# A change to a kernel

A Trainium2 kernel in raw Bass. Each change is traced through the code before it is run; then its result is given, and at the end why.

## The inputs

From the reference program:

~~~python
D_MODEL = 1024
BATCH = 1
SEQ = 256
DEPTH = 2
D_MIX = D_MODEL
CONV_W = D_MIX // 4
CONV_K = 31
POOL_W = D_MIX // 4
POOL_WINDOWS = (2, 4, 8, 16)
POOL_G = 4
POOL_GW = POOL_W // POOL_G
HEAD_DIM = 64
ATTN_W = D_MIX // 2
N_HEADS = ATTN_W // HEAD_DIM
IDX_HEADS = 4
IDX_DIM = 64
TOPK_MAX = 256
Q_BLOCK = 128
ROPE_THETA = 10000.0
PLE_DIM = 256
EPS = 1e-6
SPLITS = (CONV_W, CONV_W, CONV_W,
          POOL_W, POOL_W,
          ATTN_W, ATTN_W, ATTN_W, ATTN_W,
          IDX_HEADS * IDX_DIM, IDX_DIM, IDX_HEADS)
D_IN = 3 * CONV_W + 2 * POOL_W + 4 * ATTN_W + IDX_HEADS * IDX_DIM + IDX_DIM + IDX_HEADS
CTX_LEN = 256
GRID_W = 64
NEG_INF = -1e30
GLA_HEADS = 6
GLA_DK = 32
GLA_DV = 64
GLA_LOWRANK = 16
GLA_TAU = 16.0
GLA_CHUNK = 16
ROPE_BASE = 10000.0
SC_WIDTH = 256
SC_GROUPS = 4
NA_HEADS = 6
NA_DH = 64
NA_WIN_ROWS = 8
NA_WIN_COLS = 16
FFN_DIM = 2816
GLA_QK = GLA_HEADS * GLA_DK
GLA_V = GLA_HEADS * GLA_DV
NA_W = NA_HEADS * NA_DH
_drawn_inputs = setup_inputs
def setup_inputs(seed=0):
    out = dict(first_inputs(seed))
    for name, value in second_inputs(seed + 1).items():
        if name != "x":
            out[name + "_2"] = value
    return out
def setup_inputs(seed=0):
    import zlib
    import numpy as np
    out = dict(_drawn_inputs(seed))
    spreads = {}
    factors = {'conv_dw_b': 4.73,
     'conv_ln_b': 8.0,
     'conv_pw_b': 5.814,
     'pool_b': 6.271,
     'gla_wg2_fw_2': 2.916,
     'gla_bg_fw_2': 8.0,
     'gla_wg2_bw_2': 2.872,
     'gla_bg_bw_2': 8.0,
     'gla_norm_g_2': 6.386,
     'sc_conv_b_2': 8.0,
     'na_rpb_2': 64.0,
     'ffn_conv_b_2': 7.119,
     'norm_ffn_g_2': 2.962}
    for name, (base, spread) in spreads.items():
        noise = np.random.default_rng([zlib.crc32(name.encode()), seed]).standard_normal(out[name].shape)
        drawn = base * np.exp(spread * noise) if base else spread * noise
        out[name] = __import__('jax').numpy.asarray(drawn.astype(out[name].dtype))
    for name, factor in factors.items():
        out[name] = (out[name] * factor).astype(out[name].dtype)
    return out
~~~

## The kernel

This version passes the check below. Parts that the changes do not touch are left out, as marked.

~~~python
from contextlib import ExitStack
import numpy as np
import concourse.bass as bass
from concourse import mybir
F32 = mybir.dt.float32
F32R = mybir.dt.float32r
ALU = mybir.AluOpType
ACT = mybir.ActivationFunctionType
AX_X = mybir.AxisListType.X
P = 128
T = 256
TC = 512
TT = T // P
NTOK = TC // P
D = 1024
KS = D // P
DEPTH = 2
UNIT = 1024
# ... lines 19 to 46 left out
GH, GDK, GDV = 6, 32, 64
NAH = 6
FFN = 2816
FT = FFN // P
CH = 32
# ... lines 52 to 55 left out
Z2 = {n: TILES2.index(n) for n in TILES2}
# ... lines 57 to 60 left out
def param_columns():
    cols, at = {}, 0
    def add(name, n):
        nonlocal at
        cols[name] = at
        at += n
# ... lines 67 to 71 left out
    for l in range(DEPTH):
        for name, n in (("nmix", KS), ("nffn", KS), ("bada", 48), ("glag", 1), ("scw", 6), ("scbias", 2),
                        ("fw", 3 * 2 * FT), ("fb", 2 * FT)):
            add(f"{name}{l}", n)
    add("fin2", KS)
    add("cvec", 2 * KS)
    return cols, at
PC, NPC = param_columns()
ROW_U = 4
# ... lines 81 to 106 stand in the diff
            add([UNIT], t >= NATIVE_FROM)
            rows(2 if t in ROWS1 else 0)
        add([UNIT] * (2 + KS + KS))
    for l in range(DEPTH):
        rows(ROW_U if l > 0 else 0)
        add([2 * VW] * 4)
        for i in range(NFIRST):
            add([UNIT])
            rows(2 if l == 0 and i in ROWS2 else 0)
        add([2 * VW] * 4 + [UNIT] * (NZ2 - NFIRST))
        rows(BESIDE_ROWS[l] * ROW_U)
        add([UNIT] * KS)
# ... lines 119 to 134 stand in the diff
    out, at = {}, 0
    for name, n in names:
        out[name] = (at, n)
        at += n
    return out, at
CC, NCC = layout([("ident", P), ("ones", P), ("ones256", P), ("blk", P), ("glrone", 1), ("sel", 10), ("qsc", 1), ("blk2", 2)])
# ... lines 141 to 147 stand in the diff
            if name not in sems:
                sems[name] = ctx.enter_context(nc.semaphore(name))
            return sems[name]
        def sb(stack, name, shape, dt=F32):
            return stack.enter_context(nc.sbuf_tensor(name, shape, dt))
# ... lines 153 to 155 left out
        RAWB = sb(ctx, "RAWB", [P, RAW, UNIT])
        WHI = sb(ctx, "WHI", [P, SPL, UNIT], F32R)
        WLO = sb(ctx, "WLO", [P, SPL, UNIT], F32R)
        CST = sb(ctx, "CST", [P, NCC])
        PRM = sb(ctx, "PRM", [P, NPC])
        MOD = sb(ctx, "MOD", [P, DEPTH, 48, 2])
# ... lines 162 to 169 left out
        def prm_col(name, i=0, n=1):
            a = PC[name] + i
            return PRM[:, a:a + n]
        st = ExitStack()
# ... lines 174 to 219 left out
        st = ExitStack()
# ... lines 221 to 229 left out
        st = ExitStack()
# ... lines 231 to 237 left out
        st = ExitStack()
        SQ2 = sb(st, "SQ2", [P, KS, TC])
        TB2 = sb(st, "TB2", [P, KS, TC])
        st.close()
        st = ExitStack()
        HHI = sb(st, "HHI", [P, FT, TC], F32R)
# ... lines 244 to 249 stand in the diff
            a, n = C1[name]
            return K1[:, a:a + n]
        def c2v(name):
            a, n = C2[name]
            return K2[:, a:a + n]
        def bc(ap, n):
            return ap.unsqueeze(1).broadcast_to([ap.shape[0], n, ap.shape[1]])
        def bl(ap, n):
            return ap.unsqueeze(2).broadcast_to([ap.shape[0], ap.shape[1], n])
# ... lines 259 to 269 left out
        def keys(j, c, nt):
            if j == 0:
                at, w = CH * (c * (c + 1) // 2), CH * (c + 1)
            elif j == 1:
                at, w = 320 + (0, 128, 256, 320)[c], (128, 128, 64, 32)[c]
            else:
                at, w = 672 + c * P, P
            return EK[:, at * nt:(at + w) * nt].rearrange("p (i k) -> p i k", i=nt)
# ... lines 278 to 288 left out
        def state(kind, j, h):
            if j == 2:
                at = 1536 + P * kind + GDV * (h - 4)
            else:
                at = (512 * j if kind < 2 else 1024 + T * j) + T * (kind % 2) + GDV * h
            return SZ[:, at:at + GDV]
# ... lines 295 to 298 left out
            def nth(self, name, k=1):
                self.seen[name] = self.seen.get(name, 0) + k
                return self.seen[name]
# ... lines 302 to 306 left out
        def items2(uc):
            return [(pr, qt, T if own else TC, own) for pr in range(NAH // 2) for own in ((False, True) if uc else (False,))
                    for qt in range(TT)]
        def ends_pair(it, uc=False):
            return it[1] == TT - 1 and it[3] == uc
        SH1, SC1, G1, SH2, SC2, G2 = (KS * i for i in range(6))
        block = ctx.enter_context(nc.Block())
        @block.sync
        def _(sp):
            def load_x(k):
                sp.dma_start(X[:, 2 * k:2 * k + 2, 0:T], xt[:, 2 * k:2 * k + 2, 0:T]).then_inc(S(f"ld_x{k}"), 16)
            load_x(0)
            for u in range(NU):
                if u in (1, 2):
                    load_x(u + u - 1)
                    if u == 1:
# ... lines 323 to 329 stand in the diff
                    else:
                        sp.wait_ge(S("lo_ready"), SPLIT_NO[w] + 1)
                n = UNIT if ORDER[u] < 0 else WIDTHS[ORDER[u]]
                sp.dma_start(RAWB[:, u % RAW, 0:n], ws[u, :, 0:n]).then_inc(S(f"raw{u % RAW}"), 16)
            sp.wait_ge(S("x_new"), KS * (DEPTH + 2))
            sp.dma_start(out, X[:, :, 0:T]).then_inc(S("stored"), 16)
            sp.wait_ge(S("stored"), 16)
        @block.gpsimd
        def _(pool):
# ... lines 339 to 341 left out
            pool.dma_start(CST[:], cc).then_inc(S("ld_cst"), 16)
            pool.dma_start(PRM[:, KS:], prm[:, KS:]).then_inc(S("ld_prm"), 16)
            for l in range(DEPTH):
# ... lines 345 to 348 left out
                pool.dma_start(M1[:], mat1[l]).then_inc(S("ld_p1"), 16)
                pool.dma_start(PIN[:], ptin[l]).then_inc(S("ld_p1"), 16)
                if l == 0:
                    pool.dma_start(K1[:], c1).then_inc(S("ld_c1"), 16)
                    pool.wait_ge(S("ld_prm"), 16)
                nc.gpsimd.tensor_tensor(PB[:], prm_col(f"poolb{l}", 0, 2), prm_col(f"pools{l}", 0, 2), ALU.mult).then_inc(S("pb_ready"), 1)
                pool.wait_ge(S("z_freed"), NZ1 * l + 18)
                if l == 0:
                    pool.dma_start(X[:, :, T:TC], xt[:, :, T:TC]).then_inc(S("ld_ctx"), 16)
# ... lines 358 to 362 left out
            for l in range(DEPTH):
                pool.wait_ge(S("x_split"), me.nth("x_split", KS))
                pool.dma_start(K2[:], c2).then_inc(S("ld_c2"), 16)
                pool.dma_start(WG[:], wgp[l]).then_inc(S("ld_c2"), 16)
# ... lines 367 to 383 left out
                nc.gpsimd.memset(NB[:, :, :, :, T:], 0.0).then_inc(S("nb_zeroed"), 1)
                per_pair = 2 * TT * (2 if l < DEPTH - 1 else 1)
                for pr in range(NAH // 2):
                    if pr >= 2:
# ... lines 388 to 393 stand in the diff
        @block.tensor
        def _(pe):
            me = Side(pe, "pe")
            held, made = {}, {}
# ... lines 398 to 400 left out
            def unit():
                u = me.u
                me.u += 1
                k = SPLIT_NO[u]
                pe.wait_ge(S("lo_ready"), k + 1)
                return WHI[:, k % SPL, :], WLO[:, k % SPL, :]
            def rows(b, s0=0, s1=KS, at=0, tiles=1):
                if s0 == 0 and at == 0 and b in held:
                    pe.wait_ge(*held[b])
                for s in range(s0, s1):
                    u = R_AT[me.r]
                    if s % 2 == 0:
                        pe.wait_ge(S(f"raw{u % RAW}"), 16 * (u // RAW + 1))
                    g = 32 * (s % 4)
                    ins = nc.tensor.matmul(bank[b][g:g + 32, :], CV2[:, s, 8 - 2 * at:40 - 2 * at],
                                           RAWB[:, u % RAW, (s % 2) * 512:(s % 2 + 1) * 512],
                                           start=(s < 4 and at == 0), stop=(s >= 4 and at == tiles - 1))
                    if s % 2 == 1:
                        ins.then_inc(S("row_done"), 1)
                        me.r += 1
            def columns(b, tiles=1):
                pe.wait_ge(S("rows_copied"), me.nth("rows_copied"))
                for j in range(4):
                    ins = nc.tensor.matmul(bank[b][:, 2 * tiles * j:2 * tiles * (j + 1)], ROWS[:, j * P:(j + 1) * P],
                                           cst("sel")[:, 0:2 * tiles], start=True, stop=True)
                ins.then_inc(S("cols_ready"), 1)
                read_by(b, "mod_done")
            def fm(slabs, n, rhs, freed, given=None, given_from=0, order=None, b=None):
# ... lines 429 to 432 left out
                order = list(order or range(slabs))
                for i, s in enumerate(order):
# ... lines 435 to 443 left out
                    if i % 8 == 7 and i != slabs - 1:
                        ins.then_inc(S("unit_done"), 1)
                ins.then_inc(S("unit_done"), 1)
                read_by(b, freed)
            def native(b, freed):
# ... lines 449 to 452 left out
                pe.wait_ge(S(f"raw{u % RAW}"), 16 * (u // RAW + 1))
# ... lines 454 to 456 left out
                ins.then_inc(S("unit_done"), 1)
                read_by(b, freed)
            def fm_side_by_side(tiles, n, rhs, freed, given, order=range(KS), pause=None, between=None):
# ... lines 460 to 466 left out
                for i, s in enumerate(order):
# ... lines 468 to 472 left out
                    for b, (hi, lo) in zip(bs, ws_):
# ... lines 474 to 477 left out
                        if i == KS - 1:
                            ins.then_inc(S("unit_done"), 1)
                for b in bs:
                    read_by(b, freed)
            def tm(tts, w, given=None, between=None, b0=0):
                for u in range(4):
# ... lines 484 to 500 left out
                    ins.then_inc(S("unit_done"), 1)
# ... lines 502 to 505 left out
            def first_values():
                def part(u, units, tokens, given, done):
# ... lines 508 to 523 left out
                    if done:
                        ins.then_inc(S("unit_done"), 1)
                units = {}
# ... lines 527 to 640 left out
            for l in range(DEPTH):
# ... lines 642 to 671 left out
                def index(i):
                    qt, h, b = i // IDXH, i % IDXH, 6 + i % 2
                    nk = P * (qt + 1)
                    if b in held:
                        pe.wait_ge(*held[b])
                    ins = nc.tensor.matmul(bank[b][:, 0:nk], Z[half(h), Z1["qi"] + h // 2, qt * P:(qt + 1) * P],
                                           Z[half(h), Z1["kiwi"], 0:nk], start=True, stop=True)
                    ins.then_inc(S("idx_ready"), 1)
                    read_by(b, "idx_freed")
# ... lines 681 to 769 left out
                def ple():
                    hi, lo = unit()
                    for j in range(4):
# ... lines 773 to 780 left out
                        ins.then_inc(S("unit_done" if j == 3 else "ple_ready"), 1)
# ... lines 782 to 838 left out
            for l in range(DEPTH):
                uc = l < DEPTH - 1
# ... lines 841 to 1045 left out
                def end_of_gated(i):
# ... lines 1047 to 1050 left out
                    h = i - (3 if uc else 1)
                    if 0 <= h < 2 * BESIDE_ROWS[l]:
                        rows(3, 4 * (h % 2), 4 * (h % 2) + 4, h // 2, BESIDE_ROWS[l])
# ... lines 1054 to 1068 left out
                attention(items2(uc), score2, L2, lambda e: (4 + e, 0), pv2, uc, end_of_gated)
                pe.wait_ge(S("y_split"), me.nth("y_split", 5))
                me.from_bank_0()
                for m in range(KS):
                    fm(KS, n, rhs, "wo_freed", "y_split" if m == 0 else None, 5)
                    if m == 1:
                        columns(3, BESIDE_ROWS[l])
                    stats_behind(m, n, SQ2)
                rows(5)
                spread_scales("r_tok", "r_spread", n // P)
                held[4] = (S("t_ready"), me.nth("t_ready", KS))
                fm_side_by_side(AHEAD, n, rhs, "up_freed", "x_split")
# ... lines 1081 to 1091 stand in the diff
            spread_scales("r_tok", "r_spread")
        @block.scalar
        def _(act):
            me = Side(act, "act")
            split = 0
            def A(out, in_, func=ACT.Copy, **kw):
                return nc.scalar.activation(out, in_, func, **kw)
            def split_to(n):
                nonlocal split
                while split < min(n, NW):
# ... lines 1102 to 1105 left out
                    act.wait_ge(S(f"raw{u % RAW}"), 16 * (u // RAW + 1))
                    if k >= SPL:
                        act.wait_ge(S("unit_done"), SPLIT_W[k - SPL] + 1)
                    A(WHI[:, k % SPL, 0:w], RAWB[:, u % RAW, 0:w]).then_inc(S("hi_ready"), 1)
            def rest(n=1):
                for _ in range(n):
                    me.u += 1
                    split_to(me.u + AHEAD)
            def unit(n=1):
                rest(n)
                act.wait_ge(S("unit_done"), me.u)
            def made_values(j, n):
                if j < n - 1:
                    act.wait_ge(S("v_made"), me.nth("v_made"))
                else:
                    act.wait_ge(S("unit_done"), me.u)
            def shift_hi(l, n, shift, rests=()):
                for s in range(KS):
                    if s in rests:
                        rest()
# ... lines 1126 to 1130 left out
            def copy_rows(b, tiles=1):
                me.r += tiles * ROW_U
                act.wait_ge(S("row_done"), me.r)
                if made_rows[0] > 0:
                    act.wait_ge(S("cols_ready"), me.nth("cols_ready"))
                made_rows[0] += 1
                A(ROWS[:], bank[b][:]).then_inc(S("rows_copied"), 1)
# ... lines 1138 to 1141 left out
            def squares(n, sq, s, k):
                A(sq[:, k:k + 2, 0:n], X[:, s:s + 2, 0:n], ACT.Square).then_inc(S("sq_ready"), 1)
            summed = [0]
            def residual(n, units, sq):
                ring = sq.shape[1]
                for m in range(KS + 2):
                    if m < KS:
                        rest(units)
                    if m >= 3 and m % 2 == 1 and m < KS:
                        act.wait_ge(S("wo_freed"), me.nth("wo_freed", 2))
                        if m - 3 >= ring:
                            act.wait_ge(S("sq_used"), 2 * summed[0] + (m - 5) // 2)
                        squares(n, sq, m - 3, min(m - 3, ring - 2))
                    if m >= KS:
                        act.wait_ge(S("wo_freed"), me.nth("wo_freed"))
                        if m == KS and m - 2 >= ring:
                            act.wait_ge(S("sq_used"), 2 * summed[0] + (m - 4) // 2)
                        k = min(KS, ring) - 2 + m - KS
                        A(sq[:, k, 0:n], X[:, m - 2, 0:n], ACT.Square).then_inc(S("sq_ready"), 1)
                summed[0] += 1
                me.tile += KS
            def unscaled_hi(l, s):
                A(NHI[:, s, 0:T], X[:, s, 0:T], ACT.Identity, scale=prm_col(f"norm{l}", s)).then_inc(S("xh_ready"), 1)
# ... lines 1165 to 1168 left out
            def softmax(items, lbuf, ptbuf, stb, scale, done, together, between=None):
                n = len(items)
                for i in range(n + 2):
                    if i < n:
                        k, nk = i % 3, items[i][2]
                        act.wait_ge(S("l_ready"), me.nth("l_ready"))
                        for e in range(2):
                            A(lbuf[:, k, e, 0:nk], lbuf[:, k, e, 0:nk], ACT.Exp, bias=stb[:, k, 1, e:e + 1], scale=scale,
                              accum_out=stb[:, k, 2, e:e + 1]).then_inc(S("e_ready"), 1)
# ... lines 1178 to 1195 left out
            act.dma_start(PRM[:, 0:KS], prm[:, 0:KS]).then_inc(S("ld_gain"), 16)
            act.wait_ge(S("ld_gain"), 16)
            for l in range(DEPTH):
# ... lines 1199 to 1219 left out
                for t in range(TT):
                    made_values(t, TT)
                    A(V1[:, t, :], bank[6 + t][:], ACT.Identity, scale=GR[:, 3, t:t + 1]).then_inc(S("v_freed"), 1)
                if l == 0:
                    act.wait_ge(S("ld_prm"), 16)
                    act.wait_ge(S("cv_zeroed"), 1)
                    A(CV2[:, :, 8:10], prm_col("cvec", 0, 2 * KS).rearrange("p (s c) -> p s c", c=2), ACT.Silu).then_inc(S("c_ready"), 1)
                def attend(k):
# ... lines 1228 to 1235 left out
                    if k < n:
                        s, nk = k % 3, ITEMS1[k][2]
                        act.wait_ge(S("l_ready"), me.nth("l_ready"))
                        for e in range(2):
                            A(L1[:, s, e, 0:nk], L1[:, s, e, 0:nk], ACT.Exp, bias=ST1[:, s, 1, e:e + 1], scale=HD ** -0.5,
                              accum_out=ST1[:, s, 2, e:e + 1]).then_inc(S("e_ready"), 1)
                        act.wait_ge(S("e_ready"), me.nth("e_ready", 2))
                        act.wait_ge(S("r_ready"), me.nth("r_ready"))
                        for e in range(2):
                            A(L1[:, s, e, 0:nk], L1[:, s, e, 0:nk], ACT.Identity, scale=ST1[:, s, 3, e:e + 1]).then_inc(S("p_ready"), 1)
                def beside(t):
# ... lines 1247 to 1264 left out
                for t in range(UNDIVIDED):
                    rest()
                    act.wait_ge(S("zr_ready"), me.nth("zr_ready"))
                    A(Z[:, t, :], Z[:, t, :], ACT.Identity, bias=prm_col(f"bin{l}", t)).then_inc(S("z_freed"), 1)
                    beside(t)
                for t in range(UNDIVIDED, NZ1):
# ... lines 1271 to 1275 left out
                    A(Z[:, t, :], bank[t % 4 if t < ATTEND_FROM - 1 else t % 2][:, 0:T], ACT.Identity,
                      bias=prm_col(f"bin{l}", t)).then_inc(S("z_freed"), 1)
# ... lines 1278 to 1291 left out
                    if INDEX_AT <= t < INDEX_AT + 4:
                        for i in (2 * (t - INDEX_AT), 2 * (t - INDEX_AT) + 1):
# ... lines 1294 to 1297 left out
                            A(RL[:, i % 2, 0:nk], bank[6 + i % 2][:, 0:nk], ACT.Relu, scale=HD ** -0.5).then_inc(S("idx_freed"), 1)
# ... lines 1299 to 1311 left out
                    if t == 22:
                        act.wait_ge(S("pw_ready"), me.nth("pw_ready"))
                        act.wait_ge(S("pb_ready"), l + 1)
                        for m in range(2):
                            ins = A(YP[:, m, :], bank[5][:, m * T:(m + 1) * T], ACT.Identity, bias=PB[:, m:m + 1],
                                    scale=prm_col(f"pools{l}", m))
# ... lines 1318 to 1330 left out
                def ple(u):
                    if u == 0:
                        rest()
                    for j in range(4):
                        if j < 3:
                            act.wait_ge(S("ple_ready"), me.nth("ple_ready"))
                        else:
                            act.wait_ge(S("unit_done"), me.u)
# ... lines 1339 to 1347 left out
                for m in range(2):
                    act.wait_ge(S("pw_ready"), me.nth("pw_ready"))
                    A(CT[:, m, :], bank[6 + m][:, 0:T], ACT.Identity, bias=prm_col(f"pwb{l}", m)).then_inc(S("pw_freed"), 1)
                split_hi(T, CT, 0, "y_ready", range(2))
                for m in range(KS):
                    rest()
                    if m >= 1:
                        act.wait_ge(S("wo_freed"), me.nth("wo_freed"))
                        A(ZH[:, m - 1, :], X[:, m - 1, 0:T]).then_inc(S("xh_ready"), 1)
                act.wait_ge(S("wo_freed"), me.nth("wo_freed"))
                A(ZH[:, KS - 1, :], X[:, KS - 1, 0:T]).then_inc(S("xh_ready"), 1)
                me.tile += KS
                for m in range(KS + 2):
# ... lines 1361 to 1370 left out
                    if l > 0 and m < KS:
                        act.wait_ge(S("tc_ready"), m + 1)
                        A(NHI[:, m, T:TC], TBC[:, m, :], ACT.Identity, bias=MOD[:, 0, SH1 + m, 1:2]).then_inc(S("xh_ready"), 1)
# ... lines 1374 to 1379 left out
            for l in range(DEPTH):
                uc = l < DEPTH - 1
# ... lines 1382 to 1419 left out
                def cross_exponentials():
                    act.wait_ge(S("ref_ready"), me.nth("ref_ready"))
                    act.wait_ge(S("pads_set"), l + 1)
                    for j, d, r in SETS:
                        for q in range(seqs):
                            near, far = q * T + P * (1 - d), q * T + P * d
                            at = 512 + q * T + P * (1 - d) if j == 2 else j * T + q * P
# ... lines 1427 to 1441 left out
                if l == 0:
                    for s in range(KS):
# ... lines 1444 to 1446 left out
                        A(NHI[:, s, 0:T], TB2[:, s, 0:T], ACT.Identity, bias=MOD[:, l, SH1 + s, 0:1]).then_inc(S("xh_ready"), 1)
# ... lines 1448 to 1464 left out
                A(GTA, GTA, ACT.Exp, scale=-1.0).then_inc(S("act_chain"), 1)
# ... lines 1466 to 1468 left out
                for i in range(NFIRST, NZ2):
# ... lines 1470 to 1485 left out
                    if i == 13:
                        act.wait_ge(S("z_freed"), me.nth("z_freed", 13))
                        A(ZB[:, Z2["r"]:Z2["r"] + 3, 0:n], ZB[:, Z2["r"]:Z2["r"] + 3, 0:n], ACT.Silu).then_inc(S("rsilu_ready"), 1)
# ... lines 1489 to 1508 left out
                def done2(it):
                    if ends_pair(it, uc):
# ... lines 1511 to 1516 left out
                softmax(items2(uc), L2, PT2, ST2, 1.0, done2, False, end_of_gated)
                copy_rows(3, BESIDE_ROWS[l])
                act.wait_ge(S("y_split"), me.nth("y_split", KS))
                me.from_bank_0()
                residual(n, 1, SQ2)
                guess(GR[:, 0, 0:n // P], GR[:, 2, 0:n // P], "ms_eps")
                copy_rows(5)
                shift_hi(l, n, SH2)
                act.wait_ge(S("x_split"), me.nth("x_split", KS))
                for p in range(FT + 2):
                    if p < FT:
                        for w in range(2):
                            unit()
                            j = w * FT + p
                            if w == 0 and p >= 3:
# ... lines 1532 to 1542 stand in the diff
                act.wait_ge(S("hid_split"), me.nth("hid_split", 3))
                residual(n, 3, SQF)
            guess(GR[:, 0, 0:TT], GR[:, 2, 0:TT], "ms_eps")
        @block.vector
        def _(dve):
# ... lines 1548 to 1550 left out
            def split_to(n):
                nonlocal split
                while split < min(n, NW):
# ... lines 1554 to 1558 left out
                    V.tensor_tensor(WLO[:, k % SPL, 0:w], RAWB[:, u % RAW, 0:w], WHI[:, k % SPL, 0:w].bitcast(F32),
                                    ALU.subtract).then_inc(S("lo_ready"), 1)
            def rest(n=1):
                for _ in range(n):
                    me.u += 1
                    split_to(me.u + AHEAD)
            def unit(n=1):
                rest(n)
                dve.wait_ge(S("unit_done"), me.u)
# ... lines 1568 to 1576 left out
            def add_squares(m, n, sq):
                if m < KS - 2:
                    return
                at = min(2 * (m - 5), sq.shape[1] - 2)
# ... lines 1581 to 1583 left out
                V.tensor_tensor(sq[:, 0:2, 0:n], sq[:, 0:2, 0:n], sq[:, at:at + 2, 0:n], ALU.add).then_inc(S("sq_used"), 1)
# ... lines 1585 to 1597 left out
            def divide(l, t):
                dve.wait_ge(S("unit_done"), (4 + NZ1 + 2 + 2 * KS) * l + 4 + t + 1)
                V.tensor_tensor(Z[:, t, :], bank[t][:, 0:T], MS1[:, 3, :], ALU.mult).then_inc(S("zr_ready"), 1)
            def unscaled_lo(l, s):
                dve.wait_ge(S("xh_ready"), me.nth("xh_ready"))
                V.scalar_tensor_tensor(NLO[:, s, 0:T], X[:, s, 0:T], prm_col(f"norm{l}", s), NHI[:, s, 0:T].bitcast(F32),
# ... lines 1604 to 1608 left out
            def modulation(b, tiles=1):
                l, first = taken[0] // ROW_TILES, 4 * (taken[0] % ROW_TILES)
                taken[0] += tiles
                dve.wait_ge(S("cols_ready"), me.nth("cols_ready"))
                for i in range(tiles):
                    at = slice(first + 4 * i, first + 4 * i + 4)
                    made = bank[b][:, 0:8 * tiles].rearrange("p (j r c) -> p j r c", j=4, c=2)[:, :, i, :]
# ... lines 1616 to 1621 stand in the diff
                    if i < n:
                        k, nk = i % 3, items[i][2]
                        if i >= 3:
                            dve.wait_ge(S("pt_ready"), me.nth("pt_ready", 1 if together else 2))
                        dve.wait_ge(S("s_ready"), me.nth("s_ready"))
                        for e in range(2):
                            V.tensor_tensor_reduce(out=lbuf[:, k, e, 0:nk], in0=bank[(2 * i + e) % 3][:, 0:nk], in1=bias(items[i], e),
                                                   scale=1.0, scalar=-3.0e38, op0=ALU.add, op1=ALU.max,
                                                   accum_out=stb[:, k, 0, e:e + 1]).then_inc(S("s_freed"), 1)
                        dve.wait_ge(S("s_freed"), me.nth("s_freed", 2))
                        V.tensor_scalar(stb[:, k, 1, :], stb[:, k, 0, :], -scale, None, ALU.mult).then_inc(S("l_ready"), 1)
                        if between is not None:
# ... lines 1634 to 1645 left out
            V.memset(PICK[:, NTOK - 1:NTOK], 1.0 / D).then_inc(S("ones_set"), 1)
            V.memset(PICK2[:], 0.0).then_inc(S("dve_chain"), 1)
            dve.wait_ge(S("dve_chain"), me.nth("dve_chain"))
            V.memset(PICK2[:, :, 2], 1.0 / D)
            V.memset(UP[:, :, 0:CONV_K - 1], 0.0).then_inc(S("dve_chain"), 1)
            dve.wait_ge(S("dve_chain"), me.nth("dve_chain"))
            for l in range(DEPTH):
# ... lines 1653 to 1700 left out
                def index(i):
                    qt, h = i // IDXH, i % IDXH
                    nk = P * (qt + 1)
                    dve.wait_ge(S("idx_freed"), me.nth("idx_freed"))
                    if h == 0:
                        ins = V.tensor_scalar(SC[:, qt, 0:nk], RL[:, i % 2, 0:nk], WI[:, qt, h:h + 1], None, ALU.mult)
                    else:
                        ins = V.scalar_tensor_tensor(SC[:, qt, 0:nk], RL[:, i % 2, 0:nk], WI[:, qt, h:h + 1],
                                                     SC[:, qt, 0:nk], ALU.mult, ALU.add)
                    ins.then_inc(S("rl_used"), 1)
                    dve.wait_ge(S("rl_used"), me.nth("rl_used"))
# ... lines 1712 to 1744 left out
                def attend(k):
                    n = len(ITEMS1)
                    if k < n:
# ... lines 1748 to 1751 left out
                        for e in range(2):
                            V.tensor_tensor_reduce(out=L1[:, s, e, 0:nk], in0=bank[2 + e][:, 0:nk], in1=MB[:, qt, 0:nk],
                                                   scale=1.0, scalar=-3.0e38, op0=ALU.add, op1=ALU.max,
                                                   accum_out=ST1[:, s, 0, e:e + 1]).then_inc(S("s_freed"), 1)
# ... lines 1756 to 1846 left out
                if l > 0:
# ... lines 1848 to 1850 left out
                    V.tensor_tensor(GF[:], GM[:, :, 0], prm_col("fin1", 0, KS), ALU.mult).then_inc(S("gf_made"), 1)
                    dve.wait_ge(S("rc_copied"), 1)
                me.tile += KS
                for m in range(KS):
# ... lines 1855 to 1858 left out
                    V.tensor_tensor(X[:, m, 0:T], X[:, m, 0:T], bank[me.next_tile()][:, 0:T], ALU.add).then_inc(S("wo_freed"), 1)
# ... lines 1860 to 1898 left out
            for s in range(KS + 1):
                if s == 4:
                    rest()
# ... lines 1902 to 1904 left out
                if s >= 1:
                    dve.wait_ge(S("xh_ready"), me.nth("xh_ready"))
                    dve.wait_ge(S("t_ready"), me.nth("t_ready"))
                    V.scalar_tensor_tensor(NLO[:, s - 1, 0:T], TB2[:, s - 1, 0:T], MOD[:, 0, SH1 + s - 1, 0:1],
                                           NHI[:, s - 1, 0:T].bitcast(F32), ALU.add, ALU.subtract).then_inc(S("x_split"), 1)
            for s in range(KS):
                V.scalar_tensor_tensor(X[:, s, 0:T], X[:, s, 0:T], prm_col("fin1", s), bank[4][:, T:TC],
                                       ALU.mult, ALU.mult).then_inc(S("x_new"), 1)
            def modulate(l, n, gain, shift, scale, rests=()):
                V.scalar_tensor_tensor(GM[:], MOD[:, l, scale:scale + KS, :], 1.0, bl(prm_col(gain, 0, KS), 2),
                                       ALU.add, ALU.mult).then_inc(S("dve_chain"), 1)
                dve.wait_ge(S("dve_chain"), me.nth("dve_chain"))
                for s in range(KS + 1):
                    if s in rests:
                        rest()
# ... lines 1920 to 1925 left out
                    if s >= 1:
                        dve.wait_ge(S("xh_ready"), me.nth("xh_ready"))
                        dve.wait_ge(S("t_ready"), me.nth("t_ready"))
                        for c in range(n // T):
                            w = slice(c * T, (c + 1) * T)
# ... lines 1931 to 1939 stand in the diff
                    dve.wait_ge(S("unit_done"), me.u)
                    b = bank[me.next_tile()]
                    for c in range(n // T):
                        w = slice(c * T, (c + 1) * T)
                        ins = V.scalar_tensor_tensor(X[:, m, w], b[:, w], MOD[:, l, gate + m, c:c + 1], X[:, m, w],
                                                     ALU.mult, ALU.add)
                    ins.then_inc(S("wo_freed"), 1)
# ... lines 1947 to 1949 left out
            for l in range(DEPTH):
                uc = l < DEPTH - 1
                n = TC if uc else T
                seqs = 2 if uc else 1
                nt = 2 * seqs
                if uc:
                    rest(2)
                else:
                    stats(TC)
                    modulate(l, TC, f"nmix{l}", SH1, SC1, (2, 5))
                    rest(2)
                    modulation(7)
# ... lines 1962 to 1970 left out
                def short_conv(k):
# ... lines 1972 to 1975 left out
                    V.tensor_scalar(x, a, w[1], prm_col(f"scbias{l}", k), ALU.mult, ALU.add).then_inc(S("dve_chain"), 1)
# ... lines 1977 to 2162 left out
                    me.seen["s_freed"] = 2 * len(ITEMS1) * DEPTH
                softmax(items2(uc), bias2, L2, ST2, 1.0, False, end_of_gated)
                for k in range(3):
                    dve.wait_ge(S("xh_ready"), me.nth("xh_ready"))
# ... lines 2167 to 2184 stand in the diff
                            j = w * FT + p
                            V.scalar_tensor_tensor(y[:, :, 1:], b[:, :, :-1], prm_col(f"fw{l}", j),
                                                   y[:, :, 1:], ALU.mult, ALU.add).then_inc(S("dve_chain"), 1)
                            dve.wait_ge(S("dve_chain"), me.nth("dve_chain"))
                            V.scalar_tensor_tensor(y[:, :, :-1], b[:, :, 1:], prm_col(f"fw{l}", 4 * FT + j),
                                                   y[:, :, :-1], ALU.mult, ALU.add).then_inc(S("up_freed"), 1)
                    if 1 <= p < FT + 1:
                        k = (p - 1) % 3
                        dve.wait_ge(S("fsilu_ready"), me.nth("fsilu_ready"))
                        V.tensor_tensor(CF[:, 1, k, 0:n], CF[:, 1, k, 0:n], CF[:, 0, k, 0:n], ALU.mult).then_inc(S("hid_ready"), 1)
                    if p >= 2:
                        dve.wait_ge(S("hh_ready"), me.nth("hh_ready"))
                        V.tensor_tensor(HLO[:, p - 2, 0:n], CF[:, 1, (p - 2) % 3, 0:n],
# ... lines 2198 to 2204 stand in the diff
                V.scalar_tensor_tensor(X[:, s, 0:T], X[:, s, 0:T], prm_col("fin2", s), bank[4][:, 0:T],
                                       ALU.mult, ALU.mult).then_inc(S("x_new"), 1)
def fm_units(w, cols):
    cols = np.asarray(cols)
# ... lines 2209 to 2213 left out
def tm_units(w):
    t = w.reshape(KS, P, -1).transpose(1, 0, 2)
    return [t[:, s:s + 2].reshape(P, -1) for s in range(0, KS, 2)]
def columns1():
# ... lines 2218 to 2222 left out
    for t, name in enumerate(TILES1):
# ... lines 2224 to 2228 left out
def columns2():
# ... lines 2230 to 2234 left out
    for t, name in enumerate(TILES2):
        if name == "gqa":
            out.append(q + np.arange(P))
        elif name == "gka":
# ... lines 2239 to 2246 left out
def constants():
    f = np.float32
    cc, c1, c2 = np.zeros((P, NCC), f), np.zeros((P, NC1), f), np.zeros((P, NC2), f)
# ... lines 2250 to 2284 left out
    put(c2, C2, "sin", np.sin(ang))
    tri = (i[:, None] <= i[None, :]) / 16.0
    put(c2, C2, "uf", np.concatenate([tri, np.full((P, P), 1 / 16.0)], 1))
    put(c2, C2, "ub", np.concatenate([np.full((P, P), 1 / 16.0), tri.T], 1))
    put(c2, C2, "maskf", i[:, None] <= i[None, :])
    put(c2, C2, "maskb", i[:, None] >= i[None, :])
    v = np.arange(T)
    put(c2, C2, "bd4", i[:, None] // GDK == v[None, :] // GDV)
    put(c2, C2, "bd2", i[:, None] // GDK % 2 == i[None, :] // GDV)
    put(cc, CC, "qsc", np.where(i < 64, GDK ** -0.5, 1.0)[:, None])
    put(cc, CC, "blk2", (i[:, None] // GDV == np.arange(2)[None, :]) / float(GDV))
    return cc, c1, c2
# ... lines 2297 to 2304 left out
def kernel(**inp):
    import concourse.bacc as bacc
    from concourse.bass_utils import run_bass_kernel_spmd
    a = {k: np.ascontiguousarray(v) for k, v in inp.items()}
    f = np.float32
    ws = np.zeros((NU, P, UNIT), f)
    at = 0
    def put(units):
        nonlocal at
        for u in units:
            assert u.shape[1] == WIDTHS[at]
            ws[W_AT[at], :, 0:u.shape[1]] = u
            at += 1
# ... lines 2318 to 2327 stand in the diff
        w = a["w_in"][l]
        put(tm_units(w[:, v:v + 512]))
        for t, c in enumerate(cols):
            put(fm_units(w, c))
        pw = a["ple_w"][l].reshape(2, P, KS, P).transpose(1, 2, 0, 3)
        put([pw[:, 4 * u:4 * u + 4].reshape(P, -1) for u in range(2)])
        tiles(a["w_out"][l])
        tiles(a["ple_gate_w"][l])
    cols2, v, nv = columns2()
    for l in range(DEPTH):
        w = a["w_in_2"][l]
        put(tm_units(w[:, v:v + VW]))
        for c in cols2[:NFIRST]:
            put(fm_units(w, c))
        put(tm_units(w[:, nv:nv + VW]))
        for c in cols2[NFIRST:]:
            put(fm_units(w, c))
        tiles(a["w_out_2"][l])
# ... lines 2346 to 2352 stand in the diff
        prm[:, PC[name]:PC[name] + vec.shape[1]] = vec
    for l in range(DEPTH):
        par(f"norm{l}", a["norm_g"][l])
        b = a["b_in"][l]
        par(f"bin{l}", np.concatenate([np.where(c >= 0, b[c], f(0)) for c in cols]))
        prm[:, PC[f"dww{l}"]:PC[f"dww{l}"] + 62] = a["conv_dw_w"][l].reshape(CONV_K, 2, P).transpose(2, 1, 0).reshape(P, 62)
        for name, src in (("dwb", "conv_dw_b"), ("lng", "conv_ln_g"), ("lnb", "conv_ln_b"), ("pwb", "conv_pw_b"),
                          ("poolb", "pool_b"), ("pools", "pool_scale"), ("nmix", "norm_mix_g_2"), ("nffn", "norm_ffn_g_2"),
                          ("bada", "b_ada_2"), ("scbias", "sc_conv_b_2"), ("fb", "ffn_conv_b_2"), ("scw", "sc_conv_w_2"),
                          ("fw", "ffn_conv_w_2")):
            par(f"{name}{l}", a[src][l])
        par(f"bv{l}", a["b_in"][l][v1:v1 + 512])
        par(f"glag{l}", np.concatenate([a["gla_norm_g_2"][l]] * 2))
    par("fin1", a["final_norm_g"])
# ... lines 2367 to 2372 stand in the diff
        r, o = 64 * (g % 2), 512 + P * (g // 2) + 64 * (g % 2)
        mat1[:, r:r + 64, o:o + 64] = a["pool_w"][:, g]
    wgp = np.zeros((DEPTH, 64, 192), f)
    wgp[:, 0:16], wgp[:, 16] = a["gla_wg2_fw_2"], a["gla_bg_fw_2"]
    wgp[:, 32:48], wgp[:, 48] = a["gla_wg2_bw_2"], a["gla_bg_bw_2"]
    dr, dc, inside = bias_index()
    nab = np.where(inside, a["na_rpb_2"][:, :, dr, dc], f(-1.0e30)).astype(f)
    nab = np.ascontiguousarray(nab.reshape(DEPTH, NAH, TT, P, T).transpose(0, 1, 3, 2, 4))
    def slabs(x):
        return x.T.reshape(-1, P, x.shape[0]).transpose(1, 0, 2)
    xt = np.ascontiguousarray(np.concatenate([slabs(a["x"][0]), slabs(a["ctx_2"][0])], 2))
# ... lines 2384 to 2390 stand in the diff
    r = run_bass_kernel_spmd(nc, [{f"in_{k}": v for k, v in arrays.items()}], core_ids=[0])
    y = r.results[0]["out_x"]
    return np.ascontiguousarray(y.transpose(2, 1, 0).reshape(1, T, D))
~~~

## The check

Each version is built for the chip and then run in the instruction-level simulator with its race detector on. The run must end, and the outputs must be finite and agree with the reference within bounds. A version can fail by a data race, a semaphore race, a deadlock, NaN or inf, wrong values, a read of memory that it has not written, or a refusal by the build. The simulator fills memory that was never written with NaN and refuses most reads of bytes that still belong to an earlier tile.

## Change 1, to the kernel above

~~~diff
--- before.py
+++ after.py
@@ -81,26 +81,20 @@
 ROW_TILES = 12
 BESIDE_ROWS = (5, 4)
 ROWS2 = (0, 2)
-UP_GROUPS = (1, 4, 2)
-UP_ROWS = sum(UP_GROUPS)
+DOT_TILES = range(11, 18)
+DOTS_UP = range(5, 2 * FT, 3)
+DOTS_DOWN = (3, 2, 2, 2, 2, 2, 2, 0)
 RAW, SPL, AHEAD = 4, 3, 2
-def up_half(l, m):
-    return l == 0 and m % 2 == 0 and 4 <= m < 4 + 4 * UP_ROWS
-def up_group(m):
-    tile = (m - 4) // 4
-    for b, n in enumerate(UP_GROUPS):
-        if tile < n:
-            return 5 + b, tile, n
-        tile -= n
-def up_end(m):
-    return m % 4 == 2 and up_half(0, m) and up_group(m)[1] == up_group(m)[2] - 1
+ROW, DOT = -1, -2
 def stream():
-    widths, native, rows_at = [], [], []
+    widths, native, beside = [], [], []
     def add(ws, unsplit=False):
         widths.extend(ws)
         native.extend([unsplit] * len(ws))
     def rows(units):
-        rows_at.extend([len(widths) + AHEAD] * units)
+        beside.extend([(len(widths) + AHEAD, ROW)] * units)
+    def dots(units):
+        beside.extend([(len(widths) + AHEAD, DOT)] * units)
     for l in range(DEPTH):
         add([UNIT] * 4)
         for t in range(NZ1):
@@ -119,16 +113,20 @@
         rows(ROW_U)
         for m in range(2 * FT):
             add([UNIT])
-            rows(2 if up_half(l, m) else 0)
-        add([UNIT, UNIT, 6 * P] * KS)
+            dots(l == 0 and m in DOTS_UP)
+        for m in range(KS):
+            add([UNIT, UNIT, 6 * P])
+            dots(DOTS_DOWN[m] if l == 0 else 0)
     order = []
     for w in range(len(widths)):
-        order.extend([-1] * rows_at.count(w) + [w])
+        order.extend([kind for at, kind in beside if at == w] + [w])
     return widths, native, order
 WIDTHS, NATIVE, ORDER = stream()
 NW, NU = len(WIDTHS), len(ORDER)
 W_AT = [ORDER.index(w) for w in range(NW)]
-R_AT = [u for u in range(NU) if ORDER[u] < 0]
+R_AT = [u for u in range(NU) if ORDER[u] == ROW]
+D_AT = [u for u in range(NU) if ORDER[u] == DOT]
+DOT_N = [2 if t < ROW_TILES + 4 else 1 for t in DOT_TILES for _ in range(4)]
 SPLIT_W = [w for w in range(NW) if not NATIVE[w]]
 SPLIT_NO = [sum(not x for x in NATIVE[:w]) for w in range(NW)]
 def layout(names):
@@ -141,7 +139,7 @@
 C1, NC1 = layout([("perm", P), ("cos", T), ("sin", T), ("causal", 2 * T), ("win0", 4 * T), ("win1", 4 * P)])
 C2, NC2 = layout([("perm", P), ("cos", T), ("sin", T), ("uf", T), ("ub", T), ("maskf", P), ("maskb", P),
                   ("bd4", T), ("bd2", P)])
-def build(nc, ws, prm, cc, c1, c2, xt, ptin, mat1, wgp, nab, out):
+def build(nc, ws, prm, crep, cc, c1, c2, xt, ptin, mat1, wgp, nab, out):
     with ExitStack() as ctx:
         sems = {}
         def S(name):
@@ -244,6 +242,8 @@
         HLO = sb(st, "HLO", [P, FT, TC], F32R)
         CF = sb(st, "CF", [P, 2, 3, TC])
         SQF = sb(st, "SQF", [P, 4, TC])
+        CREP = sb(st, "CREP", [P, 2, D])
+        DP = sb(st, "DP", [P, D])
         st.close()
         bank = [ctx.enter_context(nc.psum_tensor(f"bank{i}", [P, 512], F32)) for i in range(8)]
         def c1v(name):
@@ -323,7 +323,9 @@
                         load_x(2)
                 if u >= RAW:
                     w = ORDER[u - RAW]
-                    if w < 0:
+                    if w == DOT:
+                        sp.wait_ge(S("dot_summed"), sum(DOT_N[:D_AT.index(u - RAW) + 1]))
+                    elif w == ROW:
                         sp.wait_ge(S("row_done"), R_AT.index(u - RAW) + 1)
                     elif NATIVE[w]:
                         sp.wait_ge(S("unit_done"), w + 1)
@@ -388,6 +390,9 @@
                         pool.wait_ge(S("s_freed"), me.nth("s_freed", per_pair))
                     for e in range(2):
                         pool.dma_start(NB[:, pr % 2, e, :, 0:T], nab[l, 2 * pr + e]).then_inc(S(f"ld_nb{pr % 2}"), 16)
+                if l == 0:
+                    pool.wait_ge(S("wo_freed"), KS * DEPTH + 1)
+                    pool.dma_start(CREP[:], crep).then_inc(S("ld_crep"), 16)
                 pool.wait_ge(S("s_freed"), me.nth("s_freed", 2 * per_pair))
                 pool.wait_ge(S("y_split"), me.nth("y_split", KS))
                 pool.wait_ge(S("x_split"), me.nth("x_split", KS))
@@ -1081,11 +1086,6 @@
                 columns(5)
                 for m in range(AHEAD, 2 * FT):
                     fm(KS, n, rhs, "up_freed")
-                    if uc and up_end(m - 2):
-                        columns(up_group(m - 2)[0], up_group(m - 2)[2])
-                    if up_half(l, m):
-                        b, at, tiles = up_group(m)
-                        rows(b, 2 * (m % 4), 2 * (m % 4) + 4, at, tiles)
                 for m in range(KS):
                     fm(FT, n, lambda s: (HHI[:, s, 0:n], HLO[:, s, 0:n]), "wo_freed", "hid_split" if m == 0 else None)
                     stats_behind(m, n, SQF)
@@ -1532,11 +1532,12 @@
                                 act.wait_ge(S("hid_split"), me.nth("hid_split"))
                             A(CF[:, w, p % 3, 0:n], bank[me.next_tile()][:, 0:n], ACT.Identity,
                               bias=prm_col(f"fb{l}", j), scale=prm_col(f"fw{l}", 2 * FT + j)).then_inc(S("centre_ready"), 1)
-                        if uc and up_end(2 * p):
-                            copy_rows(up_group(2 * p)[0], up_group(2 * p)[2])
                     if 1 <= p < FT + 1:
                         act.wait_ge(S("up_freed"), me.nth("up_freed", 2))
                         A(CF[:, 0, (p - 1) % 3, 0:n], CF[:, 0, (p - 1) % 3, 0:n], ACT.Silu).then_inc(S("fsilu_ready"), 1)
+                    if l == 0 and p == 1:
+                        act.wait_ge(S("ld_crep"), 16)
+                        A(CREP[:], CREP[:], ACT.Silu).then_inc(S("crep_ready"), 1)
                     if p >= 2:
                         act.wait_ge(S("hid_ready"), me.nth("hid_ready"))
                         A(HHI[:, p - 2, 0:n], CF[:, 1, (p - 2) % 3, 0:n]).then_inc(S("hh_ready"), 1)
@@ -1616,6 +1617,19 @@
                     ins = V.tensor_tensor(MOD[:, l, at, :], made, bl(prm_col(f"bada{l}", at.start, 4), 2), ALU.add)
                 ins.then_inc(S("mod_done"), 1)
             taken = [0]
+            def dot():
+                k = me.nth("dot") - 1
+                u, tile = D_AT[k], DOT_TILES[k // 4]
+                l, at = tile // ROW_TILES, 4 * (tile % ROW_TILES) + k % 4
+                if k == 0:
+                    dve.wait_ge(S("crep_ready"), 1)
+                dve.wait_ge(S(f"raw{u % RAW}"), 16 * (u // RAW + 1))
+                for c in range(DOT_N[k]):
+                    if k > 0 or c > 0:
+                        dve.wait_ge(S("dot_summed"), me.nth("dot_summed"))
+                    V.tensor_tensor_reduce(out=DP[:], in0=RAWB[:, u % RAW, :], in1=CREP[:, c, :], scale=1.0,
+                                                 scalar=prm_col(f"bada{l}", at), op0=ALU.mult, op1=ALU.add,
+                                                 accum_out=MOD[:, l, at, c:c + 1]).then_inc(S("dot_summed"), 1)
             def softmax(items, bias, lbuf, stb, scale, together, between=None):
                 n = len(items)
                 for i in range(n + 1):
@@ -1931,9 +1945,11 @@
                             ins = V.scalar_tensor_tensor(NLO[:, s - 1, w], TB2[:, s - 1, w], MOD[:, l, shift + s - 1, c:c + 1],
                                                          NHI[:, s - 1, w].bitcast(F32), ALU.add, ALU.subtract)
                         ins.then_inc(S("x_split"), 1)
-            def residual(l, n, gate, units, sq, beside=None):
+            def residual(l, n, gate, units, sq, dots=(), beside=None):
                 for m in range(KS):
                     rest(units)
+                    for _ in range(dots[m] if dots else 0):
+                        dot()
                     if m == 2 and beside is not None:
                         beside()
                     add_squares(m, n, sq)
@@ -2167,18 +2183,19 @@
                     V.tensor_tensor(NLO[:, 5 + k, 0:n], OY[:, k, 0:n], NHI[:, 5 + k, 0:n].bitcast(F32),
                                     ALU.subtract).then_inc(S("y_split"), 1)
                 me.from_bank_0()
-                residual(l, n, G1, 1, SQ2, lambda: modulation(3, BESIDE_ROWS[l]))
+                residual(l, n, G1, 1, SQ2, beside=lambda: modulation(3, BESIDE_ROWS[l]))
                 dve.wait_ge(S("wo_freed"), me.nth("wo_freed", KS))
                 stats(n)
                 modulate(l, n, f"nffn{l}", SH2, SC2)
                 for p in range(FT + 2):
                     if p == 2:
                         modulation(5)
-                    if uc and up_end(2 * p - 4):
-                        modulation(up_group(2 * p - 4)[0], up_group(2 * p - 4)[2])
                     if p < FT:
                         for w in range(2):
-                            unit()
+                            rest()
+                            if l == 0 and 2 * p + w in DOTS_UP:
+                                dot()
+                            dve.wait_ge(S("unit_done"), me.u)
                             dve.wait_ge(S("centre_ready"), me.nth("centre_ready"))
                             b = seq(bank[me.next_tile()][:, 0:n], n)
                             y = seq(CF[:, w, p % 3, 0:n], n)
@@ -2198,7 +2215,12 @@
                                         HHI[:, p - 2, 0:n].bitcast(F32), ALU.subtract).then_inc(S("hid_split"), 1)
                 dve.wait_ge(S("up_freed"), me.nth("up_freed", 2 * FT))
                 dve.wait_ge(S("hid_ready"), me.nth("hid_ready", FT))
-                residual(l, n, G2, 3, SQF)
+                if l == 0:
+                    dve.wait_ge(S("dot_summed"), sum(DOT_N[:4]))
+                residual(l, n, G2, 3, SQF, DOTS_DOWN if l == 0 else ())
+                if l == 0:
+                    dve.wait_ge(S("dot_summed"), sum(DOT_N))
+                    taken[0] += len(DOT_TILES)
                 dve.wait_ge(S("wo_freed"), me.nth("wo_freed", KS))
             stats(T)
             for s in range(KS):
@@ -2318,10 +2340,16 @@
     def tiles(w, n=None):
         for m in range((w.shape[1] if n is None else n) // P):
             put(fm_units(w, m * P + np.arange(P)))
+    row_at, dot_at = iter(R_AT), iter(D_AT)
     for i in range(DEPTH * ROW_TILES):
         l, c = i // ROW_TILES, i % ROW_TILES * 512
-        for k, u in enumerate(tm_units(a["w_ada_2"][l][:, c:c + 512])):
-            ws[R_AT[i * ROW_U + k]] = u
+        w = a["w_ada_2"][l][:, c:c + 512]
+        if i in DOT_TILES:
+            for j in range(4):
+                ws[next(dot_at)] = w[:, j * P:(j + 1) * P].T
+        else:
+            for u in tm_units(w):
+                ws[next(row_at)] = u
     cols, v = columns1()
     v1 = v
     for l in range(DEPTH):
@@ -2346,7 +2374,7 @@
         for m in range(2 * FT):
             put(fm_units(a["ffn_w_up_2"][l], m % 2 * FFN + m // 2 * P + np.arange(P)))
         tiles(a["ffn_w_down_2"][l])
-    assert at == NW and len(R_AT) == DEPTH * ROW_TILES * ROW_U
+    assert at == NW and next(row_at, None) is None and next(dot_at, None) is None
     prm = np.zeros((P, NPC), f)
     def par(name, vec):
         vec = vec.reshape(-1, P).T
@@ -2367,6 +2395,7 @@
     par("fin2", a["final_norm_g_2"])
     cv = np.stack([a["c_2"][0], a["c_ctx_2"]], 1)
     prm[:, PC["cvec"]:] = cv.reshape(KS, P, 2).transpose(1, 0, 2).reshape(P, 2 * KS)
+    crep = np.ascontiguousarray(np.broadcast_to(np.stack([a["c_2"][0], a["c_ctx_2"]]), (P, 2, D)))
     mat1 = np.zeros((DEPTH, P, 768), f)
     mat1[:, :, 0:512] = a["conv_pw_w"].reshape(DEPTH, 2, P, 256).transpose(0, 2, 1, 3).reshape(DEPTH, P, 512)
     for g in range(4):
@@ -2384,7 +2413,7 @@
     ptin = np.ascontiguousarray(np.stack([slabs(a["p"][l, 0]) for l in range(DEPTH)]))
     cc, c1, c2 = constants()
     nc = bacc.Bacc("TRN2", target_bir_lowering=False, num_devices=1, dynamic_dma_scratch_size=4096)
-    arrays = dict(ws=ws, prm=prm, cc=cc, c1=c1, c2=c2, xt=xt, ptin=ptin, mat1=mat1, wgp=wgp, nab=nab)
+    arrays = dict(ws=ws, prm=prm, crep=crep, cc=cc, c1=c1, c2=c2, xt=xt, ptin=ptin, mat1=mat1, wgp=wgp, nab=nab)
     aps = {k: nc.dram_tensor(f"in_{k}", v.shape, F32, kind="ExternalInput").ap() for k, v in arrays.items()}
     out = nc.dram_tensor("out_x", (P, KS, T), F32, kind="ExternalOutput").ap()
     build(nc, out=out, **aps)
~~~

### Trace

1. Hunks, in order.
   - Constants and `stream()`: seven row tiles leave the up loop. `DOT_TILES` 11..17 become `DOT` units (-2) in `ORDER`, with new `D_AT` and `DOT_N`.
   - `build`: a new input `crep`; `CREP` [P,2,1024] and `DP` [P,1024] join the FFN arena after `SQF`.
   - SP: a slot held by a dot unit is reused after `dot_summed`.
   - Pool: loads `CREP` at `wo_freed` >= 17.
   - PE and ACT: `rows`/`columns` and `copy_rows` in the up loop go; ACT applies Silu to `CREP` at p == 1.
   - DVE: `dot()`, calls in the up loop and in `residual`, and `taken` jumps by 7.
   - Host: dot units hold transposed column blocks; `crep` is broadcast.

2. Counts. `DOTS_UP` = 5, 8, ..., 41 is 13 dots. `DOTS_DOWN` sums to 3+2·6 = 15. The total of 28 equals 7 tiles × 4. Row units fall from 96 to 68 = 17·4, so `NU` stays 96 + `NW`. `DOT_N` is 2 for the 20 units of tiles 11..15 and 1 for the 8 units of tiles 16 and 17, so it sums to 48.

3. Does the stream order match DVE's order? After `add` of up unit m at base B, `len(widths)` is B+m+1, so the dot stands before weight B+m+3. On DVE, `rest()` makes `me.u` = B+m+1 and splits all weights below B+m+3, then `dot()` follows. First trip, m=5: weights to B+7 are split, and the dot is the next raw unit. Last up trip, m=41: the same relation into the down weights. In the down loop three units are added per m, and `rest(3)` precedes the dots, so m=0 gives three dots after five down weights have been split. The orders agree.

4. Can SP starve a dot? With RAW = 4, loading unit u waits for the consumer of u-4. A weight there needs `lo_ready`, which DVE has issued by step 3. A dot there needs `sum(DOT_N[:index+1])`, reached by earlier DVE instructions. A row there keeps its own `row_done` index over `R_AT`. The slot's next DMA follows that consumption, so `raw{slot}` has one DMA in flight, and `16 * (u // RAW + 1)` means the full landing. That is the separation by slot which the Trainium skill (DMA: Bandwidth & Descriptors) asks for.

5. ACT against DVE in the down loop: ACT's first `wo_freed` wait in `residual` is at m=3, for two increments, after `rest` for m=0..3. DVE's dots at m=0 and m=1 need only weights whose high halves ACT issues in those rests, and PE's `unit_done`. DVE then gives the two increments. ACT at m=5 waits for four, given after DVE m=3, whose weights are below ACT's own `rest` of m=3. No cycle.

6. First dot, p=2, w=1. It waits `crep_ready` >= 1. ACT makes it at p=1 after `up_freed` for p=0 and after `ld_crep` 16. DVE supplies `up_freed` for p=0 without any dot (m=5 is the first). Pool issues the load once `wo_freed` reaches 17. The printed stage-one loop gives KS per layer, 16, and the stage-two residual of layer 0 gives the 17th, long before up. Pool's following waits are cumulative and do not gate this. The remaining stage-one loops with `wo_freed` are partly left out; the printed constant fits 8 per layer.

7. Does the `CREP` DMA overwrite a live arena buffer? FFN offsets in bytes are HHI 0, HLO 45056, CF 90112, SQF 102400, CREP 110592, DP 118784, end 122880. SQ2 and TB2 run 0 to 32768, so they do not meet CREP. At `wo_freed` 17 the first out-projection tile is evacuated; it needed eight `y_split`, hence all of attention's NHI/NLO writes, whose sources (OY and earlier) were read before. NB's reads precede them as well. At the other end DVE waits `dot_summed` >= 48 before leaving layer 0's down loop; layer 1's pool begins with `x_split`, incremented later by DVE. The arena reuse is ordered.

8. Space. CREP and DP add 12288 bytes to one overlaid arena. The declarations of several persistent buffers and of the other arenas are left out, so the total cannot be formed. A refusal remains possible but not shown.

9. Operand legality. `tensor_tensor_reduce` already occurs with two tensor inputs and `accum_out`. Here both inputs are fp32 SBUF starting at partition 0, so no quadrant differs. New is `scalar=prm_col(...)`, a [P,1] pointer in place of an immediate. The Trainium skill (VectorE: DVE Perf Modes) allows a scalar operand to be an fp32 immediate or a [P,1] operand; whether this builder takes one as the reduction's seed is not printed. PRM was loaded long before and its `bada` columns already serve `modulation`.

10. Values. The unit is `w[:, j*P:(j+1)*P].T`, 128×1024, so partition p holds the weights of output column jP+p over d; `CREP[:, c, :]` holds silu(c[d]) in the same d order for c_2 and c_ctx_2. The seed `bada{l}` column `at` = 4·(tile%12)+k%4 matches `modulation`'s slab, added once. Middle trip k=14: tile 14, l=1, at=10, an SC1 slab. Last k=27: tile 17, at=23, a G1 slab.

11. Is a missing c=1 ever read? Tiles 16 and 17 are layer 1 G1 (slabs 16..23) with c=0 only. Layer 1 has n=T, so `residual` loops c over one value. `modulate` reads both c of SC1 (tiles 14 and 15, both written) and SC2 (row tiles). Nothing reads the hole.

12. RAW hazards. `me.nth("dot_summed")` before every instruction but the first waits for all earlier ones, which also orders the DP rewrites. G2's tile 11 is needed at m=4; `dot_summed` >= 8 stands before the down residual, and 13 dots (26 increments) have been issued by then. All increments come from DVE in queue order, so the wait is not met by a stranger.

13. Removed block: `rows`, `columns`, `copy_rows` and `modulation` for the seven tiles go together, so `row_done`, `rows_copied`, `cols_ready` and `mod_done` lose equal counts on both sides. `taken` would have moved from 11 to 18 through groups 1+4+2; `taken[0] += 7` does the same. Host iterators skip tiles 11..17 for rows, leaving tile 18 as the next row tile in layer 1. The changed `residual` call passes `beside=` by name, so the new `dots` parameter does not capture it. `me.u` is still raised once per up unit before the `unit_done` wait.

14. Weighing: no ordering fault, no miscount and no wrong slab appeared. The remaining risks are the SBUF total and the pointer seed. The riskiest new access is pool's DMA into `CREP` over the overlaid attention arena, closed by `pool.wait_ge(S("wo_freed"), KS * DEPTH + 1)`. The forecast is a pass.

Verdict before the run: it passes the check (chance of passing: 79 in 100).

### Result

The version passed the check.

## Why change 1 passed

A near version failed with a data race:

~~~text
RaceCondition: Single-core race (core 0)
WRITE(DP) without proper synchronization with prior op WRITE(DP) which is DVE instruction #1031, but this WRITE is only synchronized with DVE instructions through #1028.
Prior Instruction I-14265 : DVE TENSOR_TENSOR_REDUCE wait:S[raw1]>=736 out=[dt.float32@DP_set:[[1024, 128], [1, 1024]], dt.float32@MOD_set+88:[[192, 128], [1, 1]]] in=[dt.float32@RAWB_set+1024:[[4096, 128], [1, 1024]], dt.float32@CREP_set:[[2048, 128], [1, 1024]], dt.float32@PRM_set+290:[[752, 128], [1, 1]], 1] isa_opcode=174 verify=True op_name=TENSOR_TENSOR_REDUCE rd1_en=True subdim=0 shape=CustomDveShape.TTSS imm2=0.0 row=2 perf_max=0 stateful=False 
[cut]
~~~

From that version to this one (the hunks that bear on the fault; 2 others are left out):

~~~diff
--- before.py
+++ after.py
@@ -127,4 +127,5 @@
 R_AT = [u for u in range(NU) if ORDER[u] == ROW]
 D_AT = [u for u in range(NU) if ORDER[u] == DOT]
+DOT_N = [2 if t < ROW_TILES + 4 else 1 for t in DOT_TILES for _ in range(4)]
 SPLIT_W = [w for w in range(NW) if not NATIVE[w]]
 SPLIT_NO = [sum(not x for x in NATIVE[:w]) for w in range(NW)]
@@ -1624,9 +1625,10 @@
                     dve.wait_ge(S("crep_ready"), 1)
                 dve.wait_ge(S(f"raw{u % RAW}"), 16 * (u // RAW + 1))
-                for c in range(2 if l == 0 or at < 2 * KS else 1):
-                    ins = V.tensor_tensor_reduce(out=DP[:], in0=RAWB[:, u % RAW, :], in1=CREP[:, c, :], scale=1.0,
+                for c in range(DOT_N[k]):
+                    if k > 0 or c > 0:
+                        dve.wait_ge(S("dot_summed"), me.nth("dot_summed"))
+                    V.tensor_tensor_reduce(out=DP[:], in0=RAWB[:, u % RAW, :], in1=CREP[:, c, :], scale=1.0,
                                                  scalar=prm_col(f"bada{l}", at), op0=ALU.mult, op1=ALU.add,
-                                                 accum_out=MOD[:, l, at, c:c + 1])
-                ins.then_inc(S("dot_done"), 1)
+                                                 accum_out=MOD[:, l, at, c:c + 1]).then_inc(S("dot_summed"), 1)
             def softmax(items, bias, lbuf, stb, scale, together, between=None):
                 n = len(items)
~~~

The easiest place to break was inside `dot()`: every `tensor_tensor_reduce` writes the whole of `DP`, and a unit with `DOT_N[k]` = 2 issues two back to back. The line that keeps it right is `dve.wait_ge(S("dot_summed"), me.nth("dot_summed"))`, under `if k > 0 or c > 0:`, together with an increment on every reduction. The targets run 1 to 47, so each reduction starts after all earlier ones have finished.

The near version put one `dot_done` increment on the last reduction of a unit and had no wait between reductions. Its message names WRITE(DP) against WRITE(DP), with prior instruction I-14265. That instruction's accumulator is `MOD_set+88`, which is layer 0, slab 44, c = 0, and it reads `CREP` from its start: the first dot's first reduction. The second write is not named; it is likely the same unit's c = 1.

The deciding rule comes from the message: two writes of the same bytes of one buffer on DVE need a wait or an explicit drain between them, queue order not being enough. The Trainium skill says the Vector engine's DRAIN does not make a read after write safe; it gives no such statement for write after write. Whether the near version would harm a chip is not run.

The trace in hindsight. Step 12 decided it: it found the wait before every reduction but the first and tied it to the `DP` rewrites. Recounted: 13 + 15 = 28 dots, 20·2 + 8 = 48 increments, 26 of them before the down loop. Step 14 ranks the `CREP` load as riskiest, while the near failure was in `DP`. Steps 7 and 13 rest partly on left-out lines: the layout of the attention arena, and `taken` standing at 11. The pass settles for the build and simulator the space total of step 8 and the pointer seed of step 9; it settles nothing for a chip.

To carry over. When a change adds consecutive Vector instructions that all write one scratch buffer, check that each waits for the previous one's completion increment, even if nothing reads the scratch.
